# A change to a kernel

A Trainium2 kernel in raw Bass. Each change is traced through the code before it is run; then its result is given, and at the end why.

## The inputs

From the reference program:

~~~python
D_MODEL = 1024
BATCH = 1
SEQ = 256
DEPTH = 1
GRID_W = 64
CTX_LEN = 256
N_MOD = 6
EPS = 1e-6
MLA_HEADS = 4
MLA_Q_RANK = 256
MLA_KV_RANK = 128
MLA_NOPE = 128
MLA_ROPE = 64
MLA_V = 128
MLA_QK = MLA_NOPE + MLA_ROPE
ROPE_AXIS = MLA_ROPE // 2
ROPE_BASE = 10000.0
Q_BLOCK = 128
ML_HEADS = 4
ML_QK = 64
ML_V = 128
ML_CHUNK = 64
CONV_W = 3
FGATE_BIAS_LO = 3.0
FGATE_BIAS_HI = 6.0
MLA_COLS = MLA_Q_RANK + MLA_KV_RANK + MLA_ROPE
ML_COLS = 2 * ML_HEADS * ML_QK + 2 * ML_HEADS * ML_V + 4 * ML_HEADS
IN_COLS = MLA_COLS + ML_COLS
MIX_WIDTH = MLA_HEADS * MLA_V + ML_HEADS * ML_V
PEER_HEADS = 8
N_KEYS = 128
N_EXPERTS = N_KEYS * N_KEYS
PEER_DK = 256
PEER_DKH = PEER_DK // 2
PEER_TOPK = 16
PEER_BLOCK = 128
DEPTH_2 = 2
HEAD_DIM = 64
N_ATTN_HEADS = 8
ATTN_WIDTH = N_ATTN_HEADS * HEAD_DIM
DILATED_PATTERNS = ((128, 1), (512, 4), (2048, 16))
ROPE_THETA = 10000.0
NEG_INF = -1e30
N_DELTA_HEADS = 4
DELTA_DK = 128
DELTA_DV = 128
DELTA_K_WIDTH = N_DELTA_HEADS * DELTA_DK
def setup_inputs(seed=0):
    out = dict(first_inputs(seed))
    for name, value in second_inputs(seed + 1).items():
        if name != "x":
            out[name + "_2"] = value
    return out
def setup_inputs(seed=0):
    import zlib
    import numpy as np
    out = dict(_drawn_inputs(seed))
    spreads = {}
    factors = {'g_norm1': 8.0,
     'g_cq': 8.0,
     'g_ckv': 8.0,
     'g_qn': 8.0,
     'g_kn': 8.0,
     'b_igate': 64.0,
     'g_mlstm': 51.064,
     'g_norm2': 22.992,
     'ffn_conv_b_2': 26.751,
     'dn_norm_w_2': 8.0,
     'norm_pre_mix_2': 4.618,
     'norm_post_mix_2': 7.254,
     'norm_pre_ffn_2': 5.313,
     'norm_post_ffn_2': 7.549}
    for name, (base, spread) in spreads.items():
        noise = np.random.default_rng([zlib.crc32(name.encode()), seed]).standard_normal(out[name].shape)
        drawn = base * np.exp(spread * noise) if base else spread * noise
        out[name] = __import__('jax').numpy.asarray(drawn.astype(out[name].dtype))
    for name, factor in factors.items():
        out[name] = (out[name] * factor).astype(out[name].dtype)
    return out
~~~

## The kernel

This version passes the check below. Parts that the changes do not touch are left out, as marked.

~~~python
from contextlib import ExitStack
import numpy as np
import concourse.bass as bass
from concourse import mybir
F32 = mybir.dt.float32
U32 = mybir.dt.uint32
ALU = mybir.AluOpType
ACT = mybir.ActivationFunctionType
AX = mybir.AxisListType
P = 128
D = 1024
KT = D // P
SEQ, CTX = 256, 256
ALL = SEQ + CTX
EPS = 1e-6
NEG = -1e30
QR, KVR, ROPE, NOPE, VD, HEADS = 256, 128, 64, 128, 128, 4
QK = NOPE + ROPE
MLQK = 64
MLA_COLS = QR + KVR + ROPE
PH, NKEYS, TOPK = 8, 128, 16
PICKS = PH * TOPK
DEPTH = 2
AH, AD = 8, 64
# ... lines 25 to 27 left out
BATCHES = [(0, 0), (0, 1), (1, 0), (1, 1)]
PARTS = [(0, 0, 0, 1), (0, 0, 1, 2)] + [(u // 4, u % 4, 0, 2) for u in range(1, 8)]
FIRST = [128 * i + 32 * b + 16 * lo for i, b, lo, hi in PARTS]
WSLOTS = 4
WCOLS = 520
SLOT = KT * WCOLS
IDENT = 0
# ... lines 35 to 43 left out
BASE = NCONST
def constants():
# ... lines 46 to 62 left out
    count = np.zeros((SEQ, SEQ))
# ... lines 64 to 70 left out
    row, col = (t // 64).astype(f), (t % 64).astype(f)
# ... lines 72 to 78 left out
    for at, table in ((ROPE1, cos), (ROPE1 + 2 * ROPE, sin), (ROPE2, cos2), (ROPE2 + 2 * AD, sin2)):
# ... lines 80 to 90 left out
def program(nc, a, out):
    with ExitStack() as ctx:
        sems = {}
        def sem(name):
            if name not in sems:
                sems[name] = ctx.enter_context(nc.semaphore(name))
            return sems[name]
        X = ctx.enter_context(nc.sbuf_tensor("residual", [P, 2, D], F32))
        XT = ctx.enter_context(nc.sbuf_tensor("activations_T", [P, KT * ALL], F32))
# ... lines 100 to 104 left out
        PS = ctx.enter_context(nc.psum_tensor("psum", [P, 8, 512], F32))
        def v(at, *dims, of=AR, parts=P):
            n = int(np.prod(dims))
            assert at + n <= of.shape[-1], (at, dims)
            ap = of[0:parts, at:at + n]
            names = "abcd"[:len(dims)]
            if len(dims) == 1:
                return ap
            return ap.rearrange(f"p ({' '.join(names)}) -> p {' '.join(names)}", **dict(zip(names[1:], dims[1:])))
# ... lines 114 to 119 left out
        ident = v(IDENT, P)
# ... lines 121 to 126 left out
        MODB = v(BASE + 4096, 4, D)
# ... lines 128 to 130 left out
        R6 = R5 + 4416
        R7 = R6 + 3072
        R8 = R7 + 2048
# ... lines 134 to 140 stand in the diff
        MACC = v(R7, 2, 512)
        MACL = v(BASE + 3072, 2, 512)
        XTv = XT[:, :].rearrange("p (k t) -> p k t", k=KT)
# ... lines 144 to 148 left out
        VML = v(R9, 4, 512)
# ... lines 150 to 167 left out
        MMASK = v(R6, 4, ALL)
        TMP = [v(R5 + n * ALL, ALL) for n in range(3)] + [v(0, ALL, of=XT)]
        COMB = v(R5 + 2880, 2, ALL)
# ... lines 171 to 178 stand in the diff
        SCR = v(LEVEL, 4, NKEYS)
        CANDR = v(LEVEL, 2, 256)
# ... lines 181 to 186 left out
        SEL = v(LEVEL + 1248, 2, 2, TOPK)
        SUM2 = v(LEVEL + 1312, 2)
# ... lines 189 to 204 stand in the diff
            return PQT[:, b % 2, :, :] if (i, b) != (0, 0) else PQT00
        NW = v(BASE, 2, D)
        HN2 = v(R9, 2, D)
# ... lines 208 to 260 left out
        SS, MS, RS, HALF, MX, SM, RC, MN = (small(32) for _ in range(8))
# ... lines 262 to 265 left out
        LF, LT1, LT2, FCOL, BCOL, IG = (small(4, 8) for _ in range(6))
        FLO, DEN = small(4), small(4)
# ... lines 268 to 277 left out
        PICKW = v(3104, 2, PICKS, of=XT)
# ... lines 279 to 282 left out
        UNIT = PICKS // 4
        AHEAD = 214
        QAT = (60, 76, 92, 104)
# ... lines 286 to 328 left out
        PAIRS = AH // 2
        ATT_STEPS = PAIRS + 2
# ... lines 331 to 350 left out
        landed, count = [], [0] * WSLOTS
# ... lines 352 to 355 left out
        at = {}
# ... lines 357 to 359 left out
        d_full, d_free, a_full, a_free = sem("d_full"), sem("d_free"), sem("a_full"), sem("a_free")
        block = ctx.enter_context(nc.Block())
        @block.tensor
        def _(pe):
            mm, turn = nc.tensor.matmul, nc.tensor.transpose
            c = {"d": 0, "a": 0, "w": 0}
            def bank_d():
                c["d"] += 1
                if c["d"] > 4:
                    pe.wait_ge(d_free, c["d"] - 4)
                return PS[:, (c["d"] - 1) % 4, :]
            def bank_a():
                c["a"] += 1
                if c["a"] > 4:
                    pe.wait_ge(a_free, c["a"] - 4)
                return PS[:, 4 + (c["a"] - 1) % 4, :]
# ... lines 376 to 384 left out
            def modulation(lo, hi):
                for b in range(lo, hi):
                    w = weights(512)
                    o = bank_d()
                    for k in range(KT):
                        ins = mm(o, SILC[:, k, 0:1].to_broadcast([P, P]), w[:, k, :], start=k == 0, stop=k == KT - 1)
                    ins.then_inc(d_full, 1)
                    was_read("d")
# ... lines 393 to 538 left out
            def mla():
# ... lines 540 to 575 left out
            def gated(i, o):
                pe.wait_ge(sem("hml_gated"), i + 1)
                for h in range(HEADS):
                    ins = turn(o[:, h * P:(h + 1) * P], HML[:, i, h * VD:(h + 1) * VD], ident)
                ins.then_inc(a_full, 1)
            def output(bank, i, b, lo, hi):
                for k in range(lo, hi):
                    ins = mm(bank, MIXT[:, k, i * P:(i + 1) * P], wout[k // 4][:, k % 4, b * 512:(b + 1) * 512], start=k == 0, stop=k == KT - 1)
                return ins
            def h2_turned(i):
                pe.wait_ge(sem("h2_ready"), i + 1)
                for h in range(2):
                    o = bank_a()
                    for q in range(4):
                        ins = turn(o[:, q * P:(q + 1) * P], H2[i][:, (4 * h + q) * P:(4 * h + q + 1) * P], ident)
                    ins.then_inc(a_full, 1)
                at["h2t"] = c["a"]
            def queries(i, b):
# ... lines 594 to 609 left out
            def first_queries(hh):
# ... lines 611 to 619 left out
            def first_scores(hh):
                pe.wait_ge(sem("keys_first"), 16)
                pe.wait_ge(a_free, at["first_pqt", hh])
                o = bank_a()
                for q in range(2):
                    ins = mm(o[:, q * P:(q + 1) * P], PQT00[:, 2 * hh + q, :], KEYS00[:, 2 * hh + q, :], start=True, stop=True)
                ins.then_inc(a_full, 1)
                at["first_sc", hh] = c["a"]
            def scores(i, b):
                pe.wait_ge(sem("keys_in"), 16)
                pe.wait_ge(a_free, at["pqt"][i, b])
                keys = KEYS[:, 4 * b:4 * b + 4, :] if b else KEYS00
                o = bank_a()
                for q in range(4):
                    ins = mm(o[:, q * P:(q + 1) * P], queries_of(i, b)[:, q, :], keys[:, q, :], start=True, stop=True)
                ins.then_inc(a_full, 1)
                at["sc"][i, b] = c["a"]
            pe.wait_ge(sem("bcol_ready"), 1)
            pe.wait_ge(sem("mconv"), 4)
            def spread(hp):
                for hh in range(2):
                    for d in range(2):
                        h = d * 4 + 2 * hp + hh
                        o = bank_d()
# ... lines 644 to 664 stand in the diff
                    o = bank_a()
                    at["gated"] = c["a"]
                    gated(0, o)
                    outputs.append(bank_d())
                    output(outputs[1], 0, 1, 0, 4)
                    pe.wait_ge(a_free, at["gated"])
# ... lines 671 to 711 stand in the diff
            pe.wait_ge(a_free, at["gated"])
# ... lines 713 to 721 stand in the diff
            for b in range(4):
                coming[QAT[b] + 8] = lambda b=b: scores(1, b)
            def transposed(m, i, count):
                pe.wait_ge(sem("hn2_ready"), count)
                for h in range(2):
                    o = bank_a()
# ... lines 728 to 746 left out
            for i in range(2):
                o0, o1 = bank_d(), bank_d()
                for m in range(PICKS):
# ... lines 750 to 752 left out
                    if n == PICKS - 12:
                        at["h2_back"] = c["a"]
                    if n in added:
                        continue
                    j = summed[n]
# ... lines 758 to 765 stand in the diff
                m = following if L else first
                at["L"].append(m)
                def products(bank, half, k0, f0, tiles, moving):
                    for g in range(2):
                        e = slice((2 * half + g) * P, (2 * half + g + 1) * P)
# ... lines 771 to 805 left out
                step, turned = iter(range(ATT_STEPS)), []
# ... lines 807 to 1064 left out
                def gated(i):
                    pe.wait_ge(sem("do_gated"), 2 * L + i + 1)
                    o = bank_a()
                    for h in range(DH):
                        ins = turn(o[:, h * P:(h + 1) * P], TQ[:, 0, i, h * P:(h + 1) * P], ident)
                    ins.then_inc(a_full, 1)
                    return c["a"]
# ... lines 1072 to 1187 left out
        def _(sp):
# ... lines 1189 to 1234 left out
            for i in range(2):
                sp.wait_ge(sem("x_ready"), 4 * DEPTH + 3 + i)
                sp.dma_start(out[0, i * P:(i + 1) * P, :], X[:, i, :]).then_inc(sem("stored"), 16)
            sp.wait_ge(sem("stored"), 2 * 16)
        @block.gpsimd
        def _(pool):
            nc.gpsimd.memset(HALF[:, :], -0.5).then_inc(sem("half"), 1)
            pool.wait_ge(sem("half"), 1)
            norm = iter(range(1, 100))
            def rsqrt(n, lo=0):
                pool.wait_ge(sem("ms_ready"), next(norm))
                nc.gpsimd.tensor_tensor(RS[:, lo:n], MS[:, lo:n], HALF[:, lo:n], ALU.pow).then_inc(sem("rs_ready"), 1)
# ... lines 1247 to 1251 left out
            pool.dma_start(GOUT[:, :], a["g_mlstm"].to_broadcast([P, 512])).then_inc(sem("gout_in"), 16)
# ... lines 1253 to 1256 left out
            pool.dma_start(MMASK[:, :, :], a["mmask"].rearrange("p (a t) -> p a t", a=4)).then_inc(sem("mmask_in"), 16)
            pool.wait_ge(sem("ml_max"), 2)
            pool.dma_start(G2[:, :], a["g_norm2"].to_broadcast([P, D])).then_inc(sem("g2_in"), 16)
            pool.wait_ge(a_full, at["mla_s"][3])
# ... lines 1261 to 1278 stand in the diff
                if g == AHEAD - 30:
                    gains(0, "norm_pre_mix_2", 0)
                if g == AHEAD - 4:
                    rsqrt(1, 0)
# ... lines 1283 to 1294 stand in the diff
                    rsqrt(2, 1)
                pool.wait_ge(sem("hn2_ready"), 4 * L + 2)
# ... lines 1297 to 1317 left out
                pool.wait_ge(sem("x_ready"), 4 * L + 6)
# ... lines 1319 to 1335 left out
                    pool.wait_ge(sem("x_ready"), 4 * L + 8)
                    gains(1, "norm_post_mix_2", L + 1)
        @block.scalar
        def _(act):
            af = nc.scalar.activation
            c = {"a": 0}
            def full():
                c["a"] += 1
                act.wait_ge(a_full, c["a"])
                return PS[:, 4 + (c["a"] - 1) % 4, :]
# ... lines 1346 to 1350 left out
                ins.then_inc(sem("ss_ready"), 1)
# ... lines 1352 to 1356 left out
            ins.then_inc(sem("ss_ready"), 1)
# ... lines 1358 to 1377 left out
            ins.then_inc(sem("ss_ready"), 1)
# ... lines 1379 to 1425 left out
            af(LT1[:, :, :], LT1[:, :, :], ACT.Exp, scale=-1.0).then_inc(sem("lf_exp"), 1)
# ... lines 1427 to 1429 left out
            def mla():
                u = next(mla_step)
                if 1 <= u <= 8:
                    o = full()
                    act.copy(PT[:, (u - 1) % 2, :, :], o.rearrange("p (s q) -> p s q", s=4)).then_inc(a_free, 1)
                if u < 8:
                    o = full()
                    act.wait_ge(sem("mla_max"), u + 1)
                    af(EXPS[:, u % 2, :], o, ACT.Exp, bias=MX[:, u:u + 1], scale=float(QK) ** -0.5, accum_out=SM[:, u:u + 1]).then_inc(a_free, 1)
            mla()
            mla()
            def head_squares(i, hp, o):
                for hh in range(2):
# ... lines 1443 to 1445 left out
                    ins = af(HJUNK, o[:, hh * VD:(hh + 1) * VD], ACT.Square, accum_out=SS[:, 4 * i + h:4 * i + h + 1])
                ins.then_inc(a_free, 1)
                if hp:
                    act.drain().then_inc(sem("ss_ready"), 1)
            def gated(i):
# ... lines 1451 to 1456 stand in the diff
            def queries(i, b):
                o = full()
                act.copy(queries_of(i, b), o.rearrange("p (f t) -> p f t", f=4)).then_inc(a_free, 1)
            def scores(i, b):
                o = full()
                act.copy(SC[:, b, :, :], o.rearrange("p (c k) -> p c k", c=4)).then_inc(a_free, 1)
            def first_queries(hh):
                o = full()
                act.copy(PQT00[:, 2 * hh:2 * hh + 2, :], o[:, 0:2 * P].rearrange("p (f t) -> p f t", f=2)).then_inc(a_free, 1)
            def first_scores(hh):
                o = full()
                act.copy(SC[:, 0, 2 * hh:2 * hh + 2, :], o[:, 0:2 * P].rearrange("p (c k) -> p c k", c=2)).then_inc(a_free, 1)
            def pick_exp(k):
                i, b, lo, hi = PARTS[k]
                act.wait_ge(sem("best_ready"), k + 1)
                gw = GW[:, i, b * UNIT + lo * TOPK:b * UNIT + hi * TOPK]
                af(gw, gw, ACT.Exp).then_inc(sem("best_exp"), 1)
            def heads_mixed(i, hp):
# ... lines 1475 to 1489 stand in the diff
                        act.wait_ge(sem("x_ready" if h else "x_half"), 1)
                        e = slice(h * 512, h * 512 + 512)
# ... lines 1492 to 1512 stand in the diff
                    o = full()
                    act.copy(XTP[:, 4 * h:4 * h + 4, i * P:(i + 1) * P], o.rearrange("p (k t) -> p k t", k=4)).then_inc(a_free, 1)
            for n in range(2 * PICKS):
                i, m = n // PICKS, n % PICKS
# ... lines 1517 to 1523 stand in the diff
                    queries(1, QAT.index(n - ND))
                if n - ND - 8 in QAT:
                    b = QAT.index(n - ND - 8)
                    act.wait_ge(sem("eidx"), b + 2)
                    scores(1, b)
# ... lines 1529 to 1534 left out
                if n == AHEAD - 16:
                    act.wait_ge(sem("x_ready"), 3)
# ... lines 1537 to 1547 left out
                if j >= ND:
                    act.wait_ge(sem("v_used"), j - ND + 1)
                act.drain()
                act.mul(DIAG[:, j % ND, :], ident, PICKW[:, i, m:m + 1]).then_inc(sem("diag"), 1)
            for L in range(DEPTH):
                m = at["L"][L]
                def x_squares(i, count):
                    act.wait_ge(sem("x_ready"), count)
# ... lines 1556 to 1568 left out
                step = iter(range(ATT_STEPS))
# ... lines 1570 to 1686 left out
                    ins.then_inc(sem("ss_ready"), 1)
# ... lines 1688 to 1738 left out
                out_squares(0, 1, 2).then_inc(sem("ss_ready"), 1)
# ... lines 1740 to 1746 left out
                out_squares(1, 0, 4).then_inc(sem("ss_ready"), 1)
# ... lines 1748 to 1751 left out
        def _(dve):
            tt, ts, stt, ttr = nc.vector.tensor_tensor, nc.vector.tensor_scalar, nc.vector.scalar_tensor_tensor, nc.vector.tensor_tensor_reduce
            copy = nc.vector.tensor_copy
            c = {"d": 0, "norm": 0}
            def full():
                c["d"] += 1
                dve.wait_ge(d_full, c["d"])
                return PS[:, (c["d"] - 1) % 4, :]
            def mean_of(parts):
                c["norm"] += 1
                dve.wait_ge(sem("ss_ready"), c["norm"])
                for lo, hi, width in parts:
                    ins = ts(MS[:, lo:hi], SS[:, lo:hi], 1.0 / width, EPS, ALU.mult, ALU.add)
                ins.then_inc(sem("ms_ready"), 1)
# ... lines 1766 to 1770 left out
            def modulation(lo, hi):
                for b in range(lo, hi):
                    dst = MODB[:, b // 2 - 2, b % 2 * 512:b % 2 * 512 + 512]
                    o = full()
                    tt(dst, o, dst, ALU.add).then_inc(d_free, 1)
# ... lines 1776 to 1791 left out
            def all_of(steps):
                for _ in steps:
                    pass
# ... lines 1795 to 1905 left out
            def mla_probabilities():
                u = next(mla_early, None)
                if u is not None:
                    dve.wait_ge(a_free, at["mla_s"][u - 1])
                    nc.vector.reciprocal(RC[:, u - 1:u], SM[:, u - 1:u])
                    dve.drain()
                    ts(EXPS[:, (u - 1) % 2, :], EXPS[:, (u - 1) % 2, :], RC[:, u - 1:u], None, ALU.mult).then_inc(sem("mla_p"), 1)
            def mla():
# ... lines 1914 to 1926 left out
            ts(LT1[:, :, :], LT1[:, :, :], 1.0, None, ALU.add).then_inc(sem("lf_plus1"), 1)
# ... lines 1928 to 1930 left out
            tt(LF[:, :, :], LT2[:, :, :], LT1[:, :, :], ALU.subtract).then_inc(sem("lf_ready"), 1)
# ... lines 1932 to 1934 left out
            for d in range(2):
                o = full()
                copy(FCOL[:, :, 4 * d:4 * d + 4], o[:, 0:16].rearrange("p (j n) -> p j n", j=4)).then_inc(d_free, 1)
            dve.drain()
            tt(BCOL[:, :, :], IG[:, :, :], FCOL[:, :, :], ALU.subtract).then_inc(sem("bcol_ready"), 1)
            mla()
            def gate(i):
                dve.wait_ge(sem("rs_ready"), c["norm"])
                for h in range(HEADS):
                    e = slice(h * VD, (h + 1) * VD)
                    stt(HML[:, i, e], HML[:, i, e], RS[:, 4 * i + h:4 * i + h + 1], GOUT[:, e], ALU.mult, ALU.mult)
                dve.drain()
                tt(HML[:, i, :], HML[:, i, :], OML[:, i, :], ALU.mult).then_inc(sem("hml_gated"), 1)
            def h2_begin(i):
                tt(H2[i], X[:, i, :], MODB[:, 2, :], ALU.mult)
            def h2_end(i):
# ... lines 1951 to 2022 stand in the diff
                dve.drain()
                yield
# ... lines 2025 to 2038 left out
            def search(k):
# ... lines 2040 to 2085 left out
            def pre_norm(i, loads):
# ... lines 2087 to 2090 left out
                ts(HN2[:, i, :], HN2[:, i, :], RS[:, i:i + 1], None, ALU.mult).then_inc(sem("hn2_ready"), 1)
            def post_norm(i, weighted_by_gain):
                c["norm"] += 1
                dve.wait_ge(sem("ss_ready"), c["norm"])
                ts(MS[:, i:i + 1], SS[:, 16 + 2 * i:17 + 2 * i], 1.0 / D, EPS, ALU.mult, ALU.add)
                dve.drain()
                stt(MS[:, i:i + 1], SS[:, 17 + 2 * i:18 + 2 * i], 1.0 / D, MS[:, i:i + 1], ALU.mult, ALU.add).then_inc(sem("ms_ready"), 1)
                weighted_by_gain()
                dve.wait_ge(sem("rs_ready"), c["norm"])
                dve.drain()
                stt(X[:, i, :], MON[:, i, :], RS[:, i:i + 1], X[:, i, :], ALU.mult, ALU.add).then_inc(sem("x_ready"), 1)
                dve.drain()
            def gathered(i):
                dve.drain()
                for h in range(2):
                    e = slice(h * 512, (h + 1) * 512)
                    o = full()
                    tt(PROD[:, e], o, MODB[:, 3, e], ALU.mult).then_inc(d_free, 1)
                    dve.drain()
                    ins = tt(X[:, i, e], X[:, i, e], PROD[:, e], ALU.add)
                ins.then_inc(sem("x_ready"), 1)
# ... lines 2112 to 2118 stand in the diff
                if n in opened:
                    ts(ACC, row, w, None, ALU.mult).then_inc(sem("v_added"), 1)
                else:
                    stt(ACC, row, w, ACC, ALU.mult, ALU.add).then_inc(sem("v_added"), 1)
            def add_sum(i, half):
                e = slice(half * 512, half * 512 + 512)
                dve.drain()
# ... lines 2126 to 2135 stand in the diff
                if i == 0:
                    n = c["d"]
                    c["d"] += 4
                    dve.wait_ge(sem("h2_back"), 2)
# ... lines 2140 to 2146 left out
            for n in range(2 * PICKS):
                i, m = n // PICKS, n % PICKS
                u, r = n // UNIT, n % UNIT
                if n == 0:
                    coming = search(1)
                if n == 11:
                    coming = search(2)
                if u and r == 0:
                    coming = search(u + 2) if u < 7 else iter(())
# ... lines 2156 to 2165 stand in the diff
                    mean_of([(1, 2, D)])
                if n == 20:
                    h2_end(1)
                if n == PICKS + 26:
                    gathered(0)
                if n == AHEAD - 12:
                    dve.wait_ge(sem("nw_in0"), 16)
                    tt(HN2[:, 0, :], X[:, 0, :], NW[:, 0, :], ALU.mult)
                    mean_of([(0, 1, D)])
                if n == AHEAD - 4:
                    dve.wait_ge(sem("rs_ready"), c["norm"])
# ... lines 2177 to 2183 stand in the diff
                for half in range(2):
                    if n - half in CLOSED:
                        add_sum(CLOSED.index(n - half), half)
# ... lines 2187 to 2200 left out
            for L in range(DEPTH):
# ... lines 2202 to 2206 left out
                def quarter_sums(w, t1, t2, t4, done):
                    b11, b12, b21, b22 = (w[:, k:k + 4, f:f + 256] for k in (0, 4) for f in (0, 256))
                    tt(t1, b12, b11, ALU.subtract).then_inc(done, 1)
                    dve.drain()
                    yield
                    tt(b12, b22, b12, ALU.subtract).then_inc(done, 1)
                    tt(t2, b22, t1, ALU.subtract).then_inc(done, 1)
# ... lines 2214 to 2270 left out
                step, early = iter(range(ATT_STEPS)), iter(range(PAIRS))
# ... lines 2272 to 2283 left out
                def attend():
                    h = next(step)
                    if h < PAIRS:
                        n = 4 * h
                        for e in range(2):
                            o = full()
                            for i in range(2):
                                seg, m = slice(i * P, (1 + 2 * i) * P), n + 2 * e + i
                                ins = ttr(out=ETMP[:, h % 2, e, i:1 + 2 * i, :].rearrange("p s q -> p (s q)"), in0=o[:, seg], in1=v(DILM + i * P, (i + 1) * P),
                                          scale=float(AD) ** -0.5, scalar=-3e38, op0=ALU.add, op1=ALU.max, accum_out=MN[:, m:m + 1])
# ... lines 2294 to 2377 left out
                dve.wait_ge(sem("ss_ready"), c["norm"])
                ts(MS[:, 0:16], SS[:, 0:16], EPS, None, ALU.add).then_inc(sem("ms_ready"), 1)
# ... lines 2380 to 2634 left out
~~~

## The check

Each version is built for the chip and then run in the instruction-level simulator with its race detector on. The run must end, and the outputs must be finite and agree with the reference within bounds. A version can fail by a data race, a semaphore race, a deadlock, NaN or inf, wrong values, a read of memory that it has not written, or a refusal by the build. The simulator fills memory that was never written with NaN and refuses most reads of bytes that still belong to an earlier tile.

## Change 1, to the kernel above

~~~diff
--- before.py
+++ after.py
@@ -134,7 +134,7 @@
         R9 = R8 + 1536
         XC = v(R3, 2, D)
         G2 = v(R6, D)
-        KEYS = v(R9, 16, NKEYS)
+        KEYS = v(R8 - 512, 16, NKEYS)
         HN = v(BASE, 4, D)
         MROW = v(R7, 2 * D, parts=3)
         BROW = v(R9, 2 * D, parts=2)
@@ -171,8 +171,8 @@
         HML = v(R6 + 2048, 2, 512)
         MLPT = v(512, 2, 4, P, of=XT)
         MTMP = v(R6, 2, 512)
-        MIX1 = v(BASE, 2, 512)
-        H2 = [v(R6, D), v(BASE, D)]
+        MIX1 = [v(3584, 512, of=XT), v(R9 + 1536, 512)]
+        H2 = [v(R6, D), v(0, D, of=XT)]
         H2T = [v(BASE + 3072, KT, P), v(0, KT, P, of=XT)]
         XSQ = [v(BASE + 3072, D), v(BASE + 4096, D)]
         GW = v(ROPE1, 2, PICKS)
@@ -189,16 +189,19 @@
         assert LEVEL + 1314 <= NCONST
         YSQ0 = v(BASE + 3072, D)
         PROD = v(BASE + 6144, D)
-        DOTJ = [v(1024, D, of=XT), v(BASE + 4096, D)]
         SC = v(BASE + 8192, 4, 4, NKEYS)
         NU, NV = 5, 8
-        UROWS = [v(BASE + n, D) for n in (1024, 2048, 12288, 14336, 15360)]
-        VROWS = [v(BASE + n, D) for n in (20480, 17408, 13312, 16384, 18432, 19456, 10240, 11264)]
-        PQT = v(BASE + 21504, 2, 4, P)
+        UROWS = [v(BASE + n, D) for n in (1024, 2048, 12288, 15168, 4096)]
+        VROWS = [v(BASE + n, D) for n in (16704, 17728, 19776, 20800, 13312, 10240, 18752, 11264)]
+        PQT = v(R9, 2, 4, P)
         PQT00 = v(3072, 4, P, of=XT)
         KEYS00 = v(2048, 4, P, of=XT)
         ND = 4
-        DIAG = v(BASE + 22528, ND, P)
+        DIAG = v(R9 + 1024, ND, P)
+        def u_row(n):
+            return v(BASE, D) if n % NU == 4 and n < 19 else UROWS[n % NU]
+        def v_row(n):
+            return v(BASE + 9216, D) if n == 5 else v(1024, D, of=XT) if n == 7 else VROWS[n % NV]
         EIDX = IDX[:, 0, :].rearrange("p (i m) -> p i m", i=2)
         XTP = v(0, KT, SEQ, of=XT)
         def queries_of(i, b):
@@ -644,21 +647,41 @@
                         for j in range(4):
                             ins = turn(o[:, j * P:(j + 1) * P], BCOL[:, j, h:h + 1].to_broadcast([P, P]), ident)
                         ins.then_inc(d_full, 1)
-            spread(0)
-            for n, (i, hp) in enumerate(BATCHES):
-                mla()
+            def score_products(i, hp):
                 for hh in range(2):
                     p0 = hh * MLQK
                     o = bank_d()
                     mm(o, QF[p0:p0 + MLQK, hp, i * P:(i + 1) * P], KF[p0:p0 + MLQK, hp, :], start=True, stop=True).then_inc(d_full, 1)
+            def weights_turned(n):
+                for hh in range(2):
+                    pe.wait_ge(sem("ml_p"), 2 * n + hh + 1)
+                    o = bank_a()
+                    for s in range(4):
+                        ins = turn(o[:, s * P:(s + 1) * P], COMB[:, hh, s * P:(s + 1) * P], ident)
+                    ins.then_inc(a_full, 1)
+                at["comb", n] = c["a"]
+            def value_products(n, hp):
+                pe.wait_ge(a_free, at["comb", n])
+                o = bank_a()
+                for hh in range(2):
+                    h = 2 * hp + hh
+                    for s in range(4):
+                        ins = mm(o[:, hh * VD:(hh + 1) * VD], MLPT[:, hh, s, :], VML[:, s, h * VD:(h + 1) * VD], start=s == 0, stop=s == 3)
+                ins.then_inc(a_full, 1)
+            def h2_back(i, bank, ready):
+                for h in range(2):
+                    o = bank()
+                    for q in range(4):
+                        ins = turn(o[:, q * P:(q + 1) * P], H2T[i][:, 4 * h + q, :], ident)
+                    ins.then_inc(ready, 1)
+            spread(0)
+            for n, (i, hp) in enumerate(BATCHES[:3]):
+                mla()
+                score_products(i, hp)
                 if n < 2:
                     modulation_sum(10 + n)
-                if n == 3:
-                    h2_turned(0)
-                    first_queries(0)
-                if n != 2:
                     mla()
-                if n == 2:
+                else:
                     wout += [weights()[:, 0:4 * D].rearrange("p (k n) -> p k n", k=4) for half in range(2)]
                     outputs = [bank_d()]
                     output(outputs[0], 0, 0, 0, 4)
@@ -671,41 +694,33 @@
                     for b in range(2):
                         output(outputs[b], 0, b, 4, KT).then_inc(d_full, 1)
                     mla()
-                if n == 3:
-                    first_scores(0)
-                    outputs = [bank_d() for b in range(2)]
-                    pe.wait_ge(d_free, c["d"] - 2)
-                    output(outputs[0], 1, 0, 0, 4)
-                for hh in range(2):
-                    pe.wait_ge(sem("ml_p"), 2 * n + hh + 1)
-                    o = bank_a()
-                    for s in range(4):
-                        ins = turn(o[:, s * P:(s + 1) * P], COMB[:, hh, s * P:(s + 1) * P], ident)
-                    ins.then_inc(a_full, 1)
-                if n < 3:
-                    spread(BATCHES[n + 1][1])
-                else:
-                    output(outputs[1], 1, 1, 0, 2)
-                pe.wait_ge(a_free, c["a"])
-                o = bank_a()
-                for hh in range(2):
-                    h = 2 * hp + hh
-                    for s in range(4):
-                        ins = mm(o[:, hh * VD:(hh + 1) * VD], MLPT[:, hh, s, :], VML[:, s, h * VD:(h + 1) * VD], start=s == 0, stop=s == 3)
-                ins.then_inc(a_full, 1)
-            at["ml_v_read"] = c["a"]
-            output(outputs[1], 1, 1, 2, 4).then_inc(sem("wout_low"), 1)
+                weights_turned(n)
+                spread(BATCHES[n + 1][1])
+                if n < 2:
+                    value_products(n, hp)
+            h2_turned(0)
+            mla()
+            first_queries(0)
+            mla()
+            heads_taken = c["d"]
+            first_scores(0)
+            value_products(2, BATCHES[2][1])
+            score_products(*BATCHES[3])
+            at["ml_qk_read"] = c["d"]
+            outputs = [bank_d() for b in range(2)]
+            at["out1"] = c["d"]
+            pe.wait_ge(d_free, heads_taken)
+            output(outputs[0], 1, 0, 0, 4)
+            output(outputs[1], 1, 1, 0, 4).then_inc(sem("wout_low"), 1)
             last_read[ON_PE[at["wout"]]] = ("o", 1)
-            at["out1"] = c["d"]
-            def h2_back(i, bank, ready):
-                for h in range(2):
-                    o = bank()
-                    for q in range(4):
-                        ins = turn(o[:, q * P:(q + 1) * P], H2T[i][:, 4 * h + q, :], ident)
-                    ins.then_inc(ready, 1)
-            h2_back(0, bank_d, sem("h2_back"))
             first_queries(1)
             first_scores(1)
+            h2_back(0, bank_d, sem("h2_back"))
+            weights_turned(3)
+            value_products(3, BATCHES[3][1])
+            at["ml_v_read"] = c["a"]
+            for _ in queries(0, 1):
+                pass
             o = bank_a()
             at["gated"] = c["a"]
             gated(1, o)
@@ -713,9 +728,10 @@
             output(outputs[0], 1, 0, 4, KT).then_inc(d_full, 1)
             output(outputs[1], 1, 1, 4, KT).then_inc(d_full, 3)
             last_read[ON_PE[at["wout"] + 1]] = ("d", at["out1"])
-            coming = {6: lambda: scores(0, 1), 27: lambda: scores(0, 2), 34: lambda: h2_turned(1), 50: lambda: scores(0, 3),
+            scores(0, 1)
+            coming = {27: lambda: scores(0, 2), 34: lambda: h2_turned(1), 50: lambda: scores(0, 3),
                       PICKS - 12: lambda: h2_back(1, bank_a, a_full)}
-            for i, b, last, count in [(0, 1, 1, 1), (0, 2, 20, 8), (0, 3, 42, 8)] + [(1, b, QAT[b], 8 if b < 3 else 4) for b in range(4)]:
+            for i, b, last, count in [(0, 2, 20, 8), (0, 3, 42, 8)] + [(1, b, QAT[b], 8 if b < 3 else 4) for b in range(4)]:
                 pieces = queries(i, b)
                 for n in range(last - count + 1, last + 1):
                     coming[n] = lambda pieces=pieces, count=count: [next(pieces) for _ in range(8 // count)]
@@ -758,8 +774,8 @@
                     last = n == max(k for k in summed if k // PICKS == i)
                     pe.wait_ge(sem("diag"), j + 1)
                     pe.wait_ge(sem(f"v_row{n % NV}"), 16 * (n // NV + 1))
-                    mm(o0, DIAG[:, j % ND, :], VROWS[n % NV][:, 0:512], start=m == 0, stop=last)
-                    mm(o1, DIAG[:, j % ND, :], VROWS[n % NV][:, 512:1024], start=m == 0, stop=last).then_inc(sem("v_used"), 1)
+                    mm(o0, DIAG[:, j % ND, :], v_row(n)[:, 0:512], start=m == 0, stop=last)
+                    mm(o1, DIAG[:, j % ND, :], v_row(n)[:, 512:1024], start=m == 0, stop=last).then_inc(sem("v_used"), 1)
                 pe.drain().then_inc(d_full, 3 if i else 2)
             at["L"], at["ffn_w"], at["mix_w"] = [], [], []
             for L in range(DEPTH):
@@ -1261,18 +1277,21 @@
             pool.dma_start(KEYS00[:, :, :], a["sub_keys_T"][:, 0:4 * NKEYS].rearrange("p (c k) -> p c k", c=4)).then_inc(sem("keys_first"), 16)
             rsqrt(4)
             rsqrt(1)
-            pool.wait_ge(a_full, at["ml_v_read"])
+            pool.wait_ge(d_full, at["ml_qk_read"])
             pool.dma_start(KEYS[:, 4:16, :], a["sub_keys_T"][:, 4 * NKEYS:].rearrange("p (c k) -> p c k", c=12)).then_inc(sem("keys_in"), 16)
-            rsqrt(8, 4)
             def gains(slot, name, layer):
                 pool.dma_start(NW[:, slot, :], a[name][layer:layer + 1, :].to_broadcast([P, D])).then_inc(sem(f"nw_in{slot}"), 16)
             for g in range(2 * PICKS):
                 i, m = g // PICKS, g % PICKS
                 if g in FIRST:
                     pool.wait_ge(sem("eidx"), FIRST.index(g) + 1)
+                if g == 2:
+                    pool.wait_ge(sem("ml_p"), 2 * len(BATCHES))
                 if g == 3:
-                    pool.wait_ge(a_full, at["gated"])
-                if g == 6:
+                    pool.wait_ge(a_full, at["comb", 3])
+                if g == 5:
+                    rsqrt(8, 4)
+                if g == 13:
                     pool.wait_ge(d_full, at["out1"])
                 if g == 22:
                     rsqrt(2, 1)
@@ -1283,12 +1302,14 @@
                 where = EIDX[:, i, m:m + 1]
                 if g >= NU:
                     pool.wait_ge(sem("u_used"), g - NU + 1)
-                nc.gpsimd.indirect_dma_start(UROWS[g % NU], None, a["expert_u"], bass.IndirectOffsetOnAxis(ap=where, axis=0)).then_inc(sem(f"u_row{g % NU}"), 16)
+                nc.gpsimd.indirect_dma_start(u_row(g), None, a["expert_u"], bass.IndirectOffsetOnAxis(ap=where, axis=0)).then_inc(sem(f"u_row{g % NU}"), 16)
+                if g == 6:
+                    pool.wait_ge(a_full, at["gated"])
                 if g - NV in added:
                     pool.wait_ge(sem("v_added"), added[g - NV] + 1)
                 elif g >= NV:
                     pool.wait_ge(sem("v_used"), summed[g - NV] + 1)
-                nc.gpsimd.indirect_dma_start(VROWS[g % NV], None, a["expert_v"], bass.IndirectOffsetOnAxis(ap=where, axis=0)).then_inc(sem(f"v_row{g % NV}"), 16)
+                nc.gpsimd.indirect_dma_start(v_row(g), None, a["expert_v"], bass.IndirectOffsetOnAxis(ap=where, axis=0)).then_inc(sem(f"v_row{g % NV}"), 16)
             for L in range(DEPTH):
                 m = at["L"][L]
                 if L == 0:
@@ -1451,6 +1472,7 @@
                 o = full()
                 act.copy(MIXT[:, 4:8, i * P:(i + 1) * P], o.rearrange("p (k t) -> p k t", k=4)).then_inc(a_free, 1)
             def h2_turned(i):
+                act.wait_ge(a_full, c["a"] + 2)
                 for h in range(2):
                     o = full()
                     act.copy(H2T[i][:, 4 * h:4 * h + 4, :], o.rearrange("p (k t) -> p k t", k=4)).then_inc(a_free, 1)
@@ -1475,15 +1497,18 @@
                 o = full()
                 act.copy(HML[:, i, 2 * hp * VD:(2 * hp + 2) * VD], o[:, 0:2 * VD])
                 head_squares(i, hp, o)
-            for n, (i, hp) in enumerate(BATCHES):
+            def exponentials(n):
                 act.wait_ge(sem("ml_max"), n + 1)
                 for q in range(4):
                     af(TMP[q], TMP[q], ACT.Exp, bias=MX[:, 8 + q:9 + q])
                 af(FLO[:, :], FLO[:, :], ACT.Exp).then_inc(sem("ml_exp"), 1)
+            def weights_turned():
+                for hh in range(2):
+                    o = full()
+                    act.copy(MLPT[:, hh, :, :], o.rearrange("p (s q) -> p s q", s=4)).then_inc(a_free, 1)
+            for n, (i, hp) in enumerate(BATCHES[:3]):
+                exponentials(n)
                 mla()
-                if n == 3:
-                    h2_turned(0)
-                    first_queries(0)
                 if n == 2:
                     gated(0)
                     for h in range(2):
@@ -1492,21 +1517,27 @@
                         ins = af(XSQ[0][:, e], X[:, 0, e], ACT.Square, accum_out=SS[:, 16 + h:17 + h])
                     ins.then_inc(sem("ss_ready"), 1)
                 mla()
-                if n == 3:
-                    first_scores(0)
-                for hh in range(2):
-                    o = full()
-                    act.copy(MLPT[:, hh, :, :], o.rearrange("p (s q) -> p s q", s=4)).then_inc(a_free, 1)
-                heads_mixed(i, hp)
+                weights_turned()
+                if n < 2:
+                    heads_mixed(i, hp)
+            h2_turned(0)
+            mla()
+            exponentials(3)
+            mla()
+            first_queries(0)
+            first_scores(0)
+            heads_mixed(*BATCHES[2])
             first_queries(1)
             first_scores(1)
-            gated(1)
             pick_exp(0)
-            for b in range(2):
-                n = at["out1"] - 1 + b
-                act.wait_ge(d_full, n)
-                act.copy(MIX1[:, b, :], PS[:, (n - 1) % 4, :]).then_inc(d_free, 1)
-            coming = {2: lambda: queries(0, 1), 7: lambda: scores(0, 1), 24: lambda: queries(0, 2), 31: lambda: scores(0, 2),
+            weights_turned()
+            heads_mixed(*BATCHES[3])
+            def output_taken():
+                for b in range(2):
+                    n = at["out1"] - 1 + b
+                    act.wait_ge(d_full, n)
+                    act.copy(MIX1[b], PS[:, (n - 1) % 4, :]).then_inc(d_free, 1)
+            coming = {4: output_taken, 5: lambda: scores(0, 1), 24: lambda: queries(0, 2), 31: lambda: scores(0, 2),
                       38: lambda: h2_turned(1), 46: lambda: queries(0, 3), 54: lambda: scores(0, 3), 12: lambda: pick_exp(1), 29: lambda: pick_exp(2)}
             def turned(i):
                 for h in range(2):
@@ -1517,7 +1548,10 @@
                 u, r = n // UNIT, n % UNIT
                 if n in coming:
                     coming[n]()
-                if n == 4:
+                if n == 3:
+                    queries(0, 1)
+                    gated(1)
+                if n == 9:
                     act.wait_ge(sem("x_ready"), 2)
                     squares([(XSQ[1], X[:, 1, :], 1)])
                 if n - ND in QAT:
@@ -1951,72 +1985,6 @@
                 dve.wait_ge(sem("rs_ready"), c["norm"])
                 dve.drain()
                 stt(H2[i], H2[i], RS[:, i:i + 1], MODB[:, 1, :], ALU.mult, ALU.add).then_inc(sem("h2_ready"), 1)
-            dve.wait_ge(sem("mmask_in"), 16)
-            dve.wait_ge(sem("gout_in"), 16)
-            for n, (i, hp) in enumerate(BATCHES):
-                mla_probabilities()
-                for hh in range(2):
-                    for d in range(2):
-                        q = 2 * hh + d
-                        o = full()
-                        ttr(out=TMP[q], in0=o, in1=MMASK[:, 2 * i + d, :], scale=1.0, scalar=-3e38, op0=ALU.add, op1=ALU.max,
-                            accum_out=MN[:, 8 + q:9 + q]).then_inc(d_free, 1)
-                dve.drain()
-                ts(MX[:, 8:12], MN[:, 8:12], -1.0, None, ALU.mult)
-                stt(FLO[:, :].rearrange("p (h d) -> p h d", h=2), MN[:, 8:12].rearrange("p (h d) -> p h d", h=2), -1.0,
-                    FCOL[:, 2 + i, :].rearrange("p (d h) -> p h d", d=2)[:, 2 * hp:2 * hp + 2, :], ALU.mult, ALU.subtract)
-                dve.drain()
-                ts(FLO[:, :], FLO[:, :], 88.0, None, ALU.min).then_inc(sem("ml_max"), 1)
-                if n == 2:
-                    mean_of([(0, 4, VD)])
-                if n == 3:
-                    h2_end(0)
-                mla()
-                if n == 2:
-                    gate(0)
-                mla_probabilities()
-                dve.wait_ge(sem("ml_exp"), n + 1)
-                for hh in range(2):
-                    o = full()
-                    for d in range(2):
-                        q = 2 * hh + d
-                        ins = ttr(out=TMP[q], in0=TMP[q], in1=o, scale=float(MLQK) ** -0.5, scalar=0.0, op0=ALU.mult, op1=ALU.add, accum_out=DEN[:, q:q + 1])
-                    ins.then_inc(d_free, 1)
-                dve.drain()
-                stt(FLO[:, :], DEN[:, :], -1.0, FLO[:, :], ALU.mult, ALU.max)
-                dve.drain()
-                tt(DEN[:, :], DEN[:, :], FLO[:, :], ALU.max)
-                dve.drain()
-                nc.vector.reciprocal(RC[:, 8:12], DEN[:, :])
-                dve.drain()
-                if n == 3:
-                    mla()
-                for hh in range(2):
-                    ts(COMB[:, hh, :], TMP[2 * hh], RC[:, 8 + 2 * hh:9 + 2 * hh], None, ALU.mult)
-                dve.drain()
-                for hh in range(2):
-                    stt(COMB[:, hh, :], TMP[2 * hh + 1], RC[:, 9 + 2 * hh:10 + 2 * hh], COMB[:, hh, :], ALU.mult, ALU.add).then_inc(sem("ml_p"), 1)
-                if n < 2:
-                    modulation(10 + n, 11 + n)
-                if n == 2:
-                    dve.wait_ge(sem("g2_in"), 16)
-                    stt(MODB[:, 2, :], MODB[:, 2, :], 1.0, G2[:, :], ALU.add, ALU.mult)
-                    dve.drain()
-                    for b in range(2):
-                        e = slice(b * 512, (b + 1) * 512)
-                        o = full()
-                        tt(MTMP[:, b, :], o, MODB[:, 0, e], ALU.mult).then_inc(d_free, 1)
-                        dve.drain()
-                        tt(X[:, 0, e], X[:, 0, e], MTMP[:, b, :], ALU.add).then_inc(sem("x_ready" if b else "x_half"), 1)
-                    dve.drain()
-                    h2_begin(0)
-                    c["norm"] += 1
-                    dve.wait_ge(sem("ss_ready"), c["norm"])
-                    ts(MS[:, 0:1], SS[:, 16:17], 1.0 / D, EPS, ALU.mult, ALU.add)
-                    dve.drain()
-                    stt(MS[:, 0:1], SS[:, 17:18], 1.0 / D, MS[:, 0:1], ALU.mult, ALU.add).then_inc(sem("ms_ready"), 1)
-                if n < 3:
-                    mla()
             def top16(values, best, index, rest, n):
                 for k in range(n):
                     nc.vector.max(best[:, k, 0:8], values[:, k, :])
@@ -2112,7 +2080,7 @@
                 dve.drain()
             def add_row(n):
                 i, m, j = n // PICKS, n % PICKS, added[n]
-                row, w = VROWS[n % NV], PICKW[:, i, m:m + 1]
+                row, w = v_row(n), PICKW[:, i, m:m + 1]
                 dve.wait_ge(sem("weighted"), j + 1)
                 dve.wait_ge(sem(f"v_row{n % NV}"), 16 * (n // NV + 1))
                 dve.drain()
@@ -2126,10 +2094,73 @@
                 tt(PROD[:, e], ACC[:, e], MODB[:, 3, e], ALU.mult)
                 dve.drain()
                 tt(X[:, i, e], X[:, i, e], PROD[:, e], ALU.add)
-            for step in enumerate(search(0)):
-                if step[0] == 13:
-                    mean_of([(4, 8, VD)])
-            gate(1)
+            dve.wait_ge(sem("mmask_in"), 16)
+            dve.wait_ge(sem("gout_in"), 16)
+            for n, (i, hp) in enumerate(BATCHES):
+                if n == 3:
+                    h2_end(0)
+                mla_probabilities()
+                for hh in range(2):
+                    for d in range(2):
+                        q = 2 * hh + d
+                        o = full()
+                        ttr(out=TMP[q], in0=o, in1=MMASK[:, 2 * i + d, :], scale=1.0, scalar=-3e38, op0=ALU.add, op1=ALU.max,
+                            accum_out=MN[:, 8 + q:9 + q]).then_inc(d_free, 1)
+                dve.drain()
+                ts(MX[:, 8:12], MN[:, 8:12], -1.0, None, ALU.mult)
+                stt(FLO[:, :].rearrange("p (h d) -> p h d", h=2), MN[:, 8:12].rearrange("p (h d) -> p h d", h=2), -1.0,
+                    FCOL[:, 2 + i, :].rearrange("p (d h) -> p h d", d=2)[:, 2 * hp:2 * hp + 2, :], ALU.mult, ALU.subtract)
+                dve.drain()
+                ts(FLO[:, :], FLO[:, :], 88.0, None, ALU.min).then_inc(sem("ml_max"), 1)
+                if n == 2:
+                    mean_of([(0, 4, VD)])
+                mla()
+                if n == 2:
+                    gate(0)
+                if n == 3:
+                    mla()
+                    all_of(search(0))
+                mla_probabilities()
+                dve.wait_ge(sem("ml_exp"), n + 1)
+                for hh in range(2):
+                    o = full()
+                    for d in range(2):
+                        q = 2 * hh + d
+                        ins = ttr(out=TMP[q], in0=TMP[q], in1=o, scale=float(MLQK) ** -0.5, scalar=0.0, op0=ALU.mult, op1=ALU.add, accum_out=DEN[:, q:q + 1])
+                    ins.then_inc(d_free, 1)
+                dve.drain()
+                stt(FLO[:, :], DEN[:, :], -1.0, FLO[:, :], ALU.mult, ALU.max)
+                dve.drain()
+                tt(DEN[:, :], DEN[:, :], FLO[:, :], ALU.max)
+                dve.drain()
+                nc.vector.reciprocal(RC[:, 8:12], DEN[:, :])
+                dve.drain()
+                for hh in range(2):
+                    ts(COMB[:, hh, :], TMP[2 * hh], RC[:, 8 + 2 * hh:9 + 2 * hh], None, ALU.mult)
+                dve.drain()
+                for hh in range(2):
+                    stt(COMB[:, hh, :], TMP[2 * hh + 1], RC[:, 9 + 2 * hh:10 + 2 * hh], COMB[:, hh, :], ALU.mult, ALU.add).then_inc(sem("ml_p"), 1)
+                if n < 2:
+                    modulation(10 + n, 11 + n)
+                if n == 2:
+                    dve.wait_ge(sem("g2_in"), 16)
+                    stt(MODB[:, 2, :], MODB[:, 2, :], 1.0, G2[:, :], ALU.add, ALU.mult)
+                    dve.drain()
+                    for b in range(2):
+                        e = slice(b * 512, (b + 1) * 512)
+                        o = full()
+                        tt(MTMP[:, b, :], o, MODB[:, 0, e], ALU.mult).then_inc(d_free, 1)
+                        dve.drain()
+                        tt(X[:, 0, e], X[:, 0, e], MTMP[:, b, :], ALU.add).then_inc(sem("x_ready" if b else "x_half"), 1)
+                    dve.drain()
+                    h2_begin(0)
+                    c["norm"] += 1
+                    dve.wait_ge(sem("ss_ready"), c["norm"])
+                    ts(MS[:, 0:1], SS[:, 16:17], 1.0 / D, EPS, ALU.mult, ALU.add)
+                    dve.drain()
+                    stt(MS[:, 0:1], SS[:, 17:18], 1.0 / D, MS[:, 0:1], ALU.mult, ALU.add).then_inc(sem("ms_ready"), 1)
+                if n < 3:
+                    mla()
             pick_softmax(0)
             dve.drain()
             def h2_bank(i):
@@ -2156,10 +2187,18 @@
                 if m == 0:
                     h2 = h2_bank(i)
                 if n == 3:
+                    mean_of([(4, 8, VD)])
+                if n == 5:
+                    gate(1)
+                if n == 8:
                     dve.wait_ge(d_free, at["out1"])
-                    tt(MIX1, MIX1, MODB[:, 0, :].rearrange("p (b e) -> p b e", b=2), ALU.mult)
-                    dve.drain()
-                    tt(X[:, 1, :], X[:, 1, :], MIX1.rearrange("p b e -> p (b e)"), ALU.add).then_inc(sem("x_ready"), 1)
+                    for b in range(2):
+                        tt(MIX1[b], MIX1[b], MODB[:, 0, b * 512:(b + 1) * 512], ALU.mult)
+                    dve.drain()
+                    for b in range(2):
+                        e = slice(b * 512, (b + 1) * 512)
+                        ins = tt(X[:, 1, e], X[:, 1, e], MIX1[b], ALU.add)
+                    ins.then_inc(sem("x_ready"), 1)
                     dve.drain()
                     h2_begin(1)
                 if n == 14:
@@ -2177,7 +2216,7 @@
                     ts(HN2[:, 0, :], HN2[:, 0, :], RS[:, 0:1], None, ALU.mult).then_inc(sem("hn2_ready"), 1)
                 dve.wait_ge(sem(f"u_row{n % NU}"), 16 * (n // NU + 1))
                 dve.drain()
-                ttr(out=DOTJ[n >= UNIT], in0=UROWS[n % NU], in1=h2, scale=1.0, scalar=0.0, op0=ALU.mult, op1=ALU.add,
+                ttr(out=u_row(n), in0=u_row(n), in1=h2, scale=1.0, scalar=0.0, op0=ALU.mult, op1=ALU.add,
                     accum_out=DOT[:, i, m:m + 1]).then_inc(sem("u_used"), 1)
                 if n - LAG in added:
                     add_row(n - LAG)
~~~

### Trace

1. The diff, in order.
   - Layout: `KEYS` moves to R8-512. `MIX1` splits into XT 3584..4096 and R9+1536..2048. `H2[1]` goes to XT 0..1024. `DOTJ` is dropped. U and V rows are repacked, `PQT` goes to R9, `DIAG` to R9+1024, and `u_row`/`v_row` add special cases.
   - PE: batch 3 is taken out of the loop. Both `mla()` calls, `first_queries(0)` and `first_scores(0)` precede `value_products(2)` and `score_products` of batch 3. `queries(0,1)` and `scores(0,1)` precede the expert loop. V reads use `v_row`.
   - Pool: keys wait on d_full `ml_qk_read`. `rsqrt(8, 4)` moves to g=5. New waits stand at g=2, 3, 6 and 13.
   - ACT: `h2_turned` gains an a_full wait, batch 3 is reordered, and `gated(1)` and `output_taken` move to n=3 and n=4.
   - DVE: `search(0)` runs inside batch 3. `mean_of`, `gate(1)` and the residual move to n=3, 5 and 8. The dot product writes over its own row.

2. `KEYS`. The DMA writes `KEYS[:, 4:16]` = R8..R8+1536 = R8..R9, and R9 is not touched. Are score operands still there? Pool waits `d_full >= at["ml_qk_read"]`, a count taken after the last `score_products`, whose matmuls each increment d_full on completion. No score operand is read later. `scores` takes `KEYS00` for b=0, so R8-512..R8 is never accessed through `KEYS`.

3. R9..R9+2048 held `VML`. `PQT` covers 0..1024, `DIAG` 1024..1536, and `MIX1[1]` 1536..2048. The last VML read is `value_products(3, ...)`. ACT takes that bank in `heads_mixed(*BATCHES[3])` before its n=3 `queries(0, 1)`, its n=4 `MIX1` copy and any DIAG write. `HN2[:, 0, :]` is written at DVE n=202 over PQT only; the last PQT reader is `scores(1, 3)` at PE n=112. `HN2[:, 1, :]` covers DIAG. The left-out `pre_norm` call has to follow `gathered(1)`, since it normalises the finished X, and `pe.drain()` releases that. This closes.

4. A-bank order. PE after batch 2's turned weights: h2_turned (2), MLA, first_queries(0), MLA, first_scores(0), values 2, first_queries(1), first_scores(1), weights 3 (2), values 3, queries(0,1), gated(1), scores(0,1). ACT takes h2_turned, `mla()` u=8, u=9, first_queries(0), first_scores(0), heads 2, first_queries(1), first_scores(1), weights, heads 3, then queries(0,1) and gated at n=3 and scores at n=5. ACT's calls are two initial ones and six in the loop, so u=8 consumes one bank and u=9 none. The sequences agree, provided the unseen PE `mla` matches as before.

5. D-bank order. PE: spread 3 (4 banks), MLA, MLA, scores 3 (2), outputs (2), h2_back (2). DVE: four mask reads, `mla()`, `mla()`, `search(0)`, two scores, then `c["d"] += 4`. They agree. With `out1` = N, scores are N-3 and N-2, outputs N-1 and N, and `heads_taken` = N-4. Output banks need frees N-5 and N-4. The h2_back banks N+1 and N+2 need N-3 and N-2, which DVE frees from the scores. d_full still ends with +1 and +3, so ACT can see N-1 and N.

6. Does `search(0)` in batch 3 close a cycle? It needs `first_scores(0)` evacuated. ACT must pass `exponentials(3)`, needing ml_max 4, which DVE increments before `mla()`. PE's `h2_turned(0)` needs h2_ready 1, from `h2_end(0)` at the top of DVE n=3; Pool reaches `rsqrt(1)` before its new key wait. No cycle is seen there.
   The second `mla_probabilities()` now follows the final `mla()`. If it produced probability 7, PE could not turn it and DVE's next-to-last `mla()` would hang. `next(mla_early, None)` allows exhausted calls. MLA steps 0 and 1 precede the loop on ACT. If probability 0 is also handled there, the loop's first call produces 1 and its seventh produces 7, so the eighth is empty. The initial calls are left out, so this is a residual risk, not a fault found.

7. `MLPT`, `COMB`. ACT refills MLPT for batch 3 after `heads_mixed(*BATCHES[2])`, whose bank proves that `value_products(2)` finished. DVE refills COMB after consuming spread 3, issued after the batch-2 transposes; the Trainium skill states that matmuls complete in program order. Both close.

8. XT. `H2[1]` at 0..1024 overlaps TMP[3] and part of MLPT. DVE writes it at n=8 after `d_free >= at["out1"]`, and ACT frees that only after heads 3. `H2T[1]` lies on the same bytes as `H2[1]`. ACT's new `act.wait_ge(a_full, c["a"] + 2)` makes both transposed banks complete before the first overwrite. `v_row(7)` at 1024..2048 is issued after the `gated` wait at g=6, hence after the MLPT reads.

9. U rows. Does row 19 land on live `MODB[:, 0, :]` or `XSQ[1]`, both at BASE+4096? Rows 4, 9 and 14 use BASE instead. Row 19 waits `u_used >= 15`, so DVE n=14 has finished. Its `mean_of([(1, 2, D)])` waited for ACT's squares, and DVE n=8 read MODB 0 earlier. Closed. NW slot 0 arrives at g=184, long after BASE's row 14. The in-place dot product keeps the row until `u_used` releases it, and its result goes to `DOT`, so `u_row(n)` may be overwritten.

10. V rows. `v_row(5)` = BASE+9216..10240 lies on SC 2 and 3. `scores(0, 2)` reaches ACT at n=31, and PE puts it at 27 after earlier summed products; if row 5 were an added row, the schedule is left out. Slot 5's row 13 still waits for row 5's use. Rows 13 and 15 at BASE+10240 and 11264 follow the g=13 d_full `out1` wait, which replaces the old g=6 wait guarding the same bytes. Rows at 15168, 16704, 19776 and 20800 cover bytes whose previous owners are partly left out.

11. Norm order. ss_ready: heads i=0, X0 squares, heads i=1, X1 squares. DVE counts: n=2, n=2, expert n=3, n=14. Pool: rsqrt(4), rsqrt(1), rsqrt(8,4) at g=5, rsqrt(2,1) at g=22. DVE `gate(1)` precedes dot 5, while Pool reaches g=5 needing only u_used up to 0. ACT n=3 waits for gate(1), and DVE dots 0..4 need only rows 0..4, already issued. V row 6 waits for `gated` after U row 6 is issued. ACT n=4 takes outputs, DVE n=8 uses them, and ACT n=9 squares. V row 8's wait on v_used comes after U row 8, so DVE n=8 and then ACT n=9 can proceed. No cycle.

12. Forecast: no fault follows from the printed lines. The riskiest new access is row 19 over MODB 0 and XSQ[1], closed by `if g >= NU: pool.wait_ge(sem("u_used"), g - NU + 1)` with the n=14 `mean_of`. Remaining doubt lies in the left-out MLA initial calls (a hang) and hidden region owners (a race). A pass is expected.

Verdict before the run: it passes the check (chance of passing: 71 in 100).

### Result

The version passed the check. It also gave the right result on a Trainium2 chip.

## Why change 1 passed

A near version deadlocked:

~~~text
DeadlockException: Deadlock detected!
simulate(): machine quiescent with 7 timeline(s) still parked — deadlock:
  Core 0: PE waits for ACT, ACT waits for PE.
  Core 0: PE is stuck at I-912 (EventSemaphore, just before kernel.py:777): d_free (Sem101) is 66 and must be >= 67. ACT I-8279 (TensorCopy, kernel.py:1539) would add 1, but comes 2 instructions after I-8276, where ACT is stuck; 222 more instructions would add to it.
  Core 0: ACT is stuck at I-8276 (Drain, just before kernel.py:1585): v_used (Sem150) is 0 and must be >= 1. PE I-915 (Matmult, kernel.py:778) would add 1, but comes 3 instructions after I-912, where PE is stuck; 190 more instructions would add to it.
[cut]
~~~

From that version to this one:

~~~diff
--- before.py
+++ after.py
@@ -1538,5 +1538,5 @@
                     act.wait_ge(d_full, n)
                     act.copy(MIX1[b], PS[:, (n - 1) % 4, :]).then_inc(d_free, 1)
-            coming = {5: output_taken, 6: lambda: scores(0, 1), 24: lambda: queries(0, 2), 31: lambda: scores(0, 2),
+            coming = {4: output_taken, 5: lambda: scores(0, 1), 24: lambda: queries(0, 2), 31: lambda: scores(0, 2),
                       38: lambda: h2_turned(1), 46: lambda: queries(0, 3), 54: lambda: scores(0, 3), 12: lambda: pick_exp(1), 29: lambda: pick_exp(2)}
             def turned(i):
~~~

The tight place is where PE opens its expert accumulators. Call `at["out1"]` N. `h2_back(0, bank_d, ...)` takes banks N+1 and N+2, so `o0, o1 = bank_d(), bank_d()` are N+3 and N+4, and `pe.wait_ge(d_free, c["d"] - 4)` asks for N-1 and N. Those two frees come only from ACT's `output_taken`. DVE's last frees before them, from the batch-3 scores, end at N-2.

ACT's diagonal loop has its own limit: with `ND = 4`, diagonal 4 waits `v_used >= 1`, and PE raises `v_used` only after it has both accumulators. `coming = {4: output_taken, ...}` runs before that wait, so both banks are free.

The near version had `5: output_taken`. Its message fits: PE needs `d_free` 67 and has 66, so N is 68. ACT is stuck at a Drain on `v_used >= 1`, and the TensorCopy that would supply 67 comes 2 instructions later. Each engine waits for the other. The differing lines also move `scores(0, 1)` from 6 to 5, but the message blames the `output_taken` copy. The rule comes from the code's counters and in-order queues, and the message confirms it.

The trace in hindsight. The forecast was right. Step 11 came nearest: it has ACT take the outputs at n=4 and finds no cycle, but it does not pair that with `v_used`. Step 5 counts the frees for N+1 and N+2 and stops before `o0` and `o1`, which need N-1 and N. The real risk was therefore only partly closed, and step 12 named row 19 as riskiest instead.



Steps 3, 4, 6, 10 and 12 rest partly on left-out lines. The pass settles step 6's hang doubt and, for the simulator's race detector, the hidden owners in step 10. The chip run gave the right result.

To carry over. When a bank evacuation is moved into a loop that also has a slot-reuse wait, count which later bank request needs that evacuation. Check that the loop reaches it before the first wait that depends on that request, here trip 4 with `ND = 4`.
